# A change to a kernel

A Trainium2 kernel in Tile. Each change is traced through the code before it is run; then its result is given, and at the end why.

## The inputs

From the reference program:

~~~python
D_MODEL = 1024
BATCH = 1
SEQ = 2048
DEPTH = 1
DEC_BATCH = 8
DEC_SEQ = 4
PAST_LEN = 16384
PAGE_SIZE = 128
MIX_WIDTH = 2 * D_MODEL
SSD_WIDTH = MIX_WIDTH // 2
SSD_HEAD_DIM = 64
SSD_HEADS = SSD_WIDTH // SSD_HEAD_DIM
SSD_GROUPS = 2
SSD_STATE = 128
SSD_CONV_DIM = SSD_WIDTH + 2 * SSD_GROUPS * SSD_STATE
GDN_WIDTH = MIX_WIDTH - SSD_WIDTH
GDN_HEAD_DIM = 128
GDN_HEADS = GDN_WIDTH // GDN_HEAD_DIM
GDN_KEY_WIDTH = GDN_HEADS * GDN_HEAD_DIM
GDN_CONV_DIM = 2 * GDN_KEY_WIDTH + GDN_WIDTH
CONV_K = 4
CHUNK = 64
NORM_EPS = 1e-6
ADA_DIM = 3 * D_MODEL
IN_SIZES = (SSD_WIDTH, SSD_CONV_DIM, SSD_HEADS, GDN_WIDTH, GDN_CONV_DIM, GDN_HEADS, GDN_HEADS)
IN_DIM = sum(IN_SIZES)
kernel_name = "hymba_ssd_gdn_adaln_step"
_first_inputs = setup_inputs
_narrow_inputs = setup_inputs
~~~

## The kernel

This version passes the check below. Parts that the changes do not touch are left out, as marked.

~~~python
from contextlib import ExitStack
import concourse.bass as bass
import concourse.tile as tile
from concourse import mybir
from concourse._compat import with_exitstack
F32 = mybir.dt.float32
F32R = mybir.dt.float32r
AF = mybir.ActivationFunctionType
ALU = mybir.AluOpType
X = mybir.AxisListType.X
P = 128
DM = 1024
SEQ = 2048
KD = 8
T = 512
NPC = SEQ // T
NC = T // P
NS = 32
SP = 1
# ... lines 20 to 26 stand in the diff
    return ap.to_broadcast(shape)
@with_exitstack
# ... lines 29 to 35 stand in the diff
    v, s, g, pe = nc.vector, nc.scalar, nc.gpsimd, nc.tensor
    cnt = [0]
    def nm(t):
        cnt[0] += 1
        return f"{t}_{cnt[0]}"
    def mk(pool, shape, tag, dt=F32):
        return pool.tile(shape, dt, tag=tag, name=nm(tag))
    const = ctx.enter_context(tc.tile_pool(name="const", bufs=1))
    dram = ctx.enter_context(tc.tile_pool(name="dram", bufs=1, space=bass.MemoryType.DRAM))
    ps1 = ctx.enter_context(tc.tile_pool(name="ps1", bufs=1, space=bass.MemoryType.PSUM))
    ps2 = ctx.enter_context(tc.tile_pool(name="ps2", bufs=2, space=bass.MemoryType.PSUM))
    ps3 = ctx.enter_context(tc.tile_pool(name="ps3", bufs=3, space=bass.MemoryType.PSUM))
    def psum(tag):
        pool = {"ip": ps3, "ch": ps2, "bk": ps2}.get(tag, ps1)
        return pool.tile([P, 512], F32, tag=tag, name=nm("p" + tag))
    mixd = dram.tile([SEQ + NS, 2 * DM], F32, name="mixd")
    gated = dram.tile([9, DM], F32, name="gated")
    zsd = dram.tile([NS, 2 * DM], F32, name="zsd")
    cs = const.tile([P, 616], F32, name="cs")
    nc.sync.dma_start(cs[:], cst)
    ident = cs[:, 0:128]
    tri = cs[:, 128:256]
    lmask = cs[:, 256:384]
    lid = cs[:, 384:512]
    tri_s = cs[0:NS, 512:544]
# ... lines 61 to 71 stand in the diff
    nc.sync.dma_start(rw[:], rows.partition_broadcast(P))
    ones = const.tile([P, P], F32, name="ones")
    g.memset(ones[:], 1.0)
    mhalf = const.tile([P, 8], F32, name="mhalf")
    g.memset(mhalf[:], -0.5)
    def rsq(out, in_):
        n = in_.shape[0]
# ... lines 79 to 128 stand in the diff
    sg = keep.tile([P, 8, P], F32, name="sg")
    g.memset(sg[:], 0.0)
    hs = keep.tile([P, 2, 512], F32, name="hs")
    g.memset(hs[:], 0.0)
    dtx = keep.tile([P, NC, 64], F32, name="dtx")
    dt2 = keep.tile([P, NC, 64], F32, name="dt2")
    p1x = keep.tile([P, NC, 64], F32, name="p1x")
    p2x = keep.tile([P, NC, 64], F32, name="p2x")
    dfs = [keep.tile([P, NC, P], F32, name=f"df{i}") for i in range(2)]
    for t in (dtx, dt2, p1x, p2x, *dfs):
        g.memset(t[:], 0.0)
    def split(hi, lo, src):
# ... lines 141 to 184 stand in the diff
            ht = mk(b2, [P, 4, P], "th")
            hv = ht[:].rearrange("p a b -> p (a b)")[:, 0:KD * NS]
            h4 = hv.rearrange("p (k b t) -> p k b t", k=KD, b=NB)
            v.tensor_tensor(h4, pt[:, 0:KD * NS].rearrange("p (k b t) -> p k b t", k=KD, b=NB),
                            _bc(s1[:, :, 1:9], [P, KD, NB, 4]), ALU.mult)
            v.tensor_tensor(h4, h4, _bc(mod[:, 0:8, 1:9], [P, KD, NB, 4]), ALU.add)
            split(hhi[:, :, T:T + NS], hlo[:, :, T:T + NS], hv.rearrange("p (k t) -> p k t", k=KD))
# ... lines 192 to 199 stand in the diff
    def gate_set(n, m, raw, tril, allones):
        def t(tag, w=24):
            return mk(b1, [P, w, m], f"g{m}_" + tag)[0:n]
        rt = raw.rearrange("p c h -> p h c")
        u = t("u")
        v.tensor_tensor(u, rt[:, 0:24, :], _bc(gbias[0:n], [n, 24, m]), ALU.add)
# ... lines 206 to 208 left out
        s.activation(e, au, AF.Exp, scale=-1.0)
# ... lines 210 to 221 left out
        sp = mk(b2 if m > 1 else const, [P, 24, m], f"g{m}_sp")[0:n]
        v.scalar_tensor_tensor(sp, u, 0.0, e, ALU.max, ALU.add)
        be = mk(b2 if m > 1 else const, [P, 8, m], f"g{m}_be")[0:n]
        s.activation(be, rt[:, 24:32, :], AF.Tanh, scale=0.5)
        v.tensor_scalar(be, be, 0.5, 0.5, ALU.mult, ALU.add)
        ag = t("ln")
        v.tensor_tensor(ag, sp, _bc(nega[0:n], [n, 24, m]), ALU.mult)
        agf = ag.rearrange("p h c -> p (h c)")
        pc = psum("bk")
# ... lines 231 to 233 left out
        gc = mk(b2 if m > 1 else const, [P, 24, m], f"g{m}_gc")[0:n]
        gcf = gc.rearrange("p h c -> p (h c)")
        v.tensor_copy(gcf, pc[0:n, 0:w24])
        ec = mk(b2 if m > 1 else const, [P, 24, m], f"g{m}_ec")[0:n]
        s.activation(ec, gc, AF.Exp)
        ed = mk(b2 if m > 1 else const, [P, 24, m], f"g{m}_ed")[0:n]
        edf = ed.rearrange("p h c -> p (h c)")
        v.tensor_tensor(edf, pc[0:n, 128:128 + w24], gcf, ALU.subtract)
        s.activation(ed, ed, AF.Exp)
        nec = mk(b2 if m > 1 else const, [P, 8, m], f"g{m}_nec")[0:n]
        v.tensor_scalar(nec, ec[:, 16:24, :], -1.0, None, ALU.mult)
        d = dict(n=n, m=m, sp=sp, be=be, gc=gc, ec=ec, ed=ed, nec=nec, ag=ag)
        if m > 1:
            et = mk(b2 if m > 1 else const, [P, 24, m], f"g{m}_et")[0:n]
            s.activation(et.rearrange("p h c -> p (h c)"), pc[0:n, 128:128 + w24], AF.Exp)
# ... lines 249 to 255 stand in the diff
        d["rd"] = rd
        return d
# ... lines 258 to 274 stand in the diff
            v.tensor_copy(raw[0:NS, NC, :], pt[0:NS, 128:160])
        state[p] = gate_set(P, NC, raw[:, 0:NC, :], tri, ones[:])
        if p == SP:
            state["s"] = gates_s(raw[0:NS, NC:NC + 1, :])
    def gates_s(raw):
        d = gate_set(NS, 1, raw, tri_s, blk_s)
        agb = mk(b1, [P, 24, NB], "gs_agb")[0:NS]
        v.tensor_tensor(agb, _bc(d["ag"][:, :, 0], [NS, 24, NB]), bm_s.unsqueeze(1).to_broadcast([NS, 24, NB]),
                        ALU.mult)
        pc = psum("bk")
        pe.matmul(pc[:, 0:24 * NB], ones[0:NS, :], agb.rearrange("p h b -> p (h b)"), start=True, stop=True)
        et = const.tile([P, 24, NB], F32, name="gs_et")
# ... lines 287 to 302 left out
    def load_w(n, sl):
        raw = mk(xr, [P, KD * P], "xin")[:].rearrange("p (k c) -> p k c", k=KD)
        nc.sync.dma_start(raw, w_in[n])
        s.copy(whi[:, sl], raw)
        g.tensor_tensor(wlo[:, sl], raw, whi[:, sl], ALU.subtract)
    def halo_terms(t0, n):
        hc = mk(b2, [P, 6, 3], "hc")
        tm = mk(b2, [P, 6, 2], "hct")
        sh = [P, n, 3]
# ... lines 312 to 318 left out
    def conv_tile(n, p, ci, hc, znext):
        sl = slot(False, znext)
        load_w(n, sl)
        lh, ll = (lambda k: whi[:, sl, k, :]), (lambda k: wlo[:, sl, k, :])
# ... lines 323 to 329 left out
        for c0, w, nb in parts:
# ... lines 331 to 349 left out
        th = mk(b2, [P, 4, P], "th")
# ... lines 351 to 354 left out
    def z_pair(n, p, mcol):
# ... lines 356 to 358 left out
        rh, rl = (lambda k: whi[:, sl:sl + 2, k, :]), (lambda k: wlo[:, sl:sl + 2, k, :])
        zt = mk(b4, [P, NC, 256], "z")
        for q in range(NC // 2):
            pp = psum("ip")
            for i in range(2):
                cols = slice((q * 2 + i) * P, (q * 2 + i + 1) * P)
                mm3(pp[:, i * 256:(i + 1) * 256].rearrange("p (a b) -> p a b", a=2), lambda k: hhi[:, k, cols],
                    lambda k: hlo[:, k, cols], rh, rl)
            th = mk(b2, [P, 4, P], "th")
            thf = th[:].rearrange("p a b -> p (a b)")
            s.activation(thf, pp[:], AF.Tanh, scale=0.5)
            v.scalar_tensor_tensor(zt[:, q * 2:q * 2 + 2, :].rearrange("p a b -> p (a b)"), thf, 1.0, pp[:],
                                   ALU.add, ALU.mult)
        if p == SP:
            pp = psum("ip")
            cols = slice(T, T + NS)
            mm3(pp[0:NS, 0:256].rearrange("p (a b) -> p a b", a=2), lambda k: hhi[:, k, cols],
                lambda k: hlo[:, k, cols], rh, rl)
            th = mk(b2, [P, 4, P], "th")
            thf = th[:].rearrange("p a b -> p (a b)")
            s.activation(thf[0:NS, 0:256], pp[0:NS, 0:256], AF.Tanh, scale=0.5)
# ... lines 380 to 383 left out
    def gdn_b1(h, p, G, qT, kT, vT):
        st = dict(h=h, p=p, G=G, qT=qT, kT=kT, vT=vT)
        hh = 16 + h
        eb = mk(b1, [P, NC, P], "E")
        nc.sync.dma_start(eb[:].rearrange("p c t -> p (c t)"),
                          G["rd"][hh * NC:(hh + 1) * NC, :].rearrange("c t -> (c t)").partition_broadcast(P))
        qd = mk(b3, [P, NC, P], "qd")
        s.activation(qd[:], eb[:], AF.Exp)
        g.tensor_tensor(eb[:], eb[:], _bc(G["gc"][:, hh, :], [P, NC, P]), ALU.subtract)
        g.affine_select(eb[:], eb[:], pattern=[[0, NC], [1, P]], compare_op=ALU.is_ge, fill=-1e30, base=0,
# ... lines 394 to 408 stand in the diff
        g.tensor_tensor(rk[:], n2[:, NC:], ri[:, NC:], ALU.mult)
        cj = mk(b4, [P, NC], "cj")
        g.tensor_tensor(cj[:], ri[:, NC:], ri[:, NC:], ALU.mult)
        g.tensor_tensor(cj[:], cj[:], G["be"][:, h, :], ALU.mult)
        sq_ = mk(b4, [P, NC], "sqs")
        g.tensor_scalar(sq_[:], ri[:, 0:NC], float(P) ** -0.5, None, ALU.mult)
        st["cj"], st["s"], st["rk"] = cj, sq_, rk
        U = mk(b2, [P, NC, P], "U")
        A = mk(b3, [P, NC, P], "A")
        for c2 in range(NC // 2):
            pk = psum("bk")
            for i in range(2):
                c = c2 * 2 + i
                ksl = kT[:, c * P:(c + 1) * P]
                pe.matmul(pk[:, i * 256:i * 256 + 128], ksl, ksl, start=True, stop=True)
                pe.matmul(pk[:, i * 256 + 128:i * 256 + 256], ksl, qT[:, c * P:(c + 1) * P], start=True, stop=True)
            for i in range(2):
                c = c2 * 2 + i
                v.scalar_tensor_tensor(U[:, c, :], pk[:, i * 256:i * 256 + 128], cj[:, c:c + 1], eb[:, c, :],
                                       ALU.mult, ALU.mult)
            v.tensor_tensor(A[:, c2 * 2:c2 * 2 + 2, :],
                            pk[:].rearrange("p (c i t) -> p c i t", c=2, i=2)[:, :, 1, :],
                            eb[:, c2 * 2:c2 * 2 + 2, :], ALU.mult)
        st["A"], st["U"] = A, U
        ud = dram.tile([4, NC, 32, 32], F32, name=nm("ud"))
        for b in range(4):
            nc.sync.dma_start(ud[b].rearrange("c j i -> j c i"), U[32 * b:32 * b + 32, :, 32 * b:32 * b + 32])
        st["ud"] = ud
        g.tensor_tensor(qd[:].rearrange("p c t -> p (c t)"), qd[:].rearrange("p c t -> p (c t)"), qT[:], ALU.mult)
# ... lines 438 to 444 stand in the diff
        nc.sync.dma_start(ulf[:], ud[:].rearrange("b c j i -> (b c) (j i)").partition_broadcast(8))
        nc.sync.dma_start(dl[:], ud[:].rearrange("b c (r g) i -> g (b c) r i", g=8))
        dlf = dl[:].rearrange("p r i -> p (r i)")
        v.tensor_tensor(dlf, dlf, lmask, ALU.mult)
        for m in range(1, 31):
            r = (m + 7) // 8
            w = 31 - m
            v.tensor_tensor(tmp[:, 0:r, 0:w], _bc(dl[:, 0:r, m], [P, r, w]),
                            ul[:, m, m + 1:32].unsqueeze(1).to_broadcast([P, r, w]), ALU.mult)
            v.tensor_tensor(dl[:, 0:r, m + 1:32], dl[:, 0:r, m + 1:32], tmp[:, 0:r, 0:w], ALU.subtract)
        v.tensor_tensor(dlf, dlf, lid, ALU.add)
        dd = dram.tile([4, NC, 32, 32], F32, name=nm("dd"))
        nc.sync.dma_start(dd[:].rearrange("b c (r g) i -> g (b c) r i", g=8), dl[:])
# ... lines 458 to 480 stand in the diff
        v.transpose(dt2[32:64, :, 32:64], df[32:64, :, 32:64])
        pw = psum("bk")
        for c in range(NC):
            pe.matmul(pw[:, c * 64:(c + 1) * 64], U[:, c, :], dtx[:, c, :], start=True, stop=True)
        pwv = pw[:, 0:NC * 64].rearrange("p (c n) -> p c n", c=NC)
        v.tensor_copy(p1x[32:64, :, 0:32], pwv[32:64, :, 0:32])
        s.copy(p1x[96:128, :, 32:64], pwv[96:128, :, 32:64])
        pz = psum("bk")
# ... lines 489 to 496 left out
        pw = psum("bk")
        for c in range(NC):
            pe.matmul(pw[:, c * 64:(c + 1) * 64], U[:, c, :], dt2[:, c, :], start=True, stop=True)
        s.copy(p2x[64:128], pw[64:128, 0:NC * 64].rearrange("p (c n) -> p c n", c=NC))
        pz = psum("bk")
# ... lines 502 to 505 left out
        st["df"] = df
    def out_coef(st_s, ss, n, m, pool):
        a = mk(pool, [P, m], "oa")[0:n]
        g.tensor_tensor(a, st_s, st_s, ALU.mult)
        g.tensor_tensor(a, a, ss, ALU.mult)
        g.tensor_scalar(a, a, 1.0 / P, EPS, ALU.mult, ALU.add)
# ... lines 512 to 516 left out
    def gdn_chain(st, zt, zc):
        h, p, G = st["h"], st["p"], st["G"]
        hh = 16 + h
        S = sg[:, h, :]
        po = psum("o")
        for c in range(NC):
            cs_ = slice(c * P, (c + 1) * P)
            p1 = psum("ch")
            pe.matmul(p1[:, 0:P], st["kT"][:, cs_], S, start=True, stop=True)
            pe.matmul(po[:, cs_], st["qd"][:, c, :], S, start=True, stop=False)
            xx = mk(b2, [P, P], "xx")
            v.scalar_tensor_tensor(xx[:], p1[:, 0:P], G["nec"][:, h, c:c + 1], st["vs"][:, c, :], ALU.mult, ALU.add)
            p2 = psum("ch")
            pe.matmul(p2[:, 0:P], st["df"][:, c, :], xx[:], start=True, stop=True)
            vp = mk(b2, [P, P], "vp")
            s.mul(vp[:], p2[:, 0:P], st["cj"][:, c:c + 1])
            p3 = psum("ch")
            pe.matmul(p3[:, 0:P], st["kd"][:, c, :], vp[:], start=True, stop=True)
            pe.matmul(po[:, cs_], st["A"][:, c, :], vp[:], start=False, stop=True)
            v.scalar_tensor_tensor(S, S, G["et"][:, hh, c:c + 1], p3[:, 0:P], ALU.mult, ALU.add)
        ss = mk(b2, [P, NC], "oss")
        jk = mk(b1, [P, P], "xjk")
        for c in range(NC):
            s.activation(jk[:], po[:, c * P:(c + 1) * P], AF.Square, accum_out=ss[:, c:c + 1])
        co = out_coef(st["s"][:], ss[:], P, NC, b2)
        mx = st["qd"]
# ... lines 543 to 545 left out
        nc.sync.dma_start(mixd[p * T:(p + 1) * T, DM + h * P:DM + (h + 1) * P].rearrange("(c t) d -> t c d", t=P),
                          mx[:])
    def ssd_out(n, py, poff, xD, ec, z0, z1, rows_, gi, p1, p2):
        t = mk(p1, [P, 512], "st")[0:n]
        v.tensor_tensor(t.rearrange("p (h d) -> p h d", h=8), poff.rearrange("p (h d) -> p h d", h=8),
                        _bc(ec, [n, 8, 64]), ALU.mult)
        g.tensor_tensor(t, t, xD, ALU.add)
        v.tensor_tensor(t, t, py, ALU.add)
# ... lines 554 to 565 stand in the diff
    def ssd_chunks(gi, p, G, xT, BT, CT, zts):
        h8 = slice(gi * 8, gi * 8 + 8)
        H = hs[:, gi, :]
        rv = G["rd"][:].rearrange("(h c) t -> h c t", c=NC)
        for c in range(NC):
            cs_ = slice(c * P, (c + 1) * P)
            psc = psum("ch")
            pe.matmul(psc[:, 0:P], BT[:, cs_], CT[:, cs_], start=True, stop=True)
            pe.transpose(psc[:, P:2 * P], BT[:, cs_], ident)
            sct = mk(b1, [P, 2, P], "sct")
            s.copy(sct[:].rearrange("p a b -> p (a b)"), psc[:, 0:2 * P])
            gms = []
            for q in range(2):
                L = mk(b3, [P, 4, P], "L")
                nc.sync.dma_start(L[:], rv[gi * 8 + q * 4:gi * 8 + q * 4 + 4, c, :].partition_broadcast(P))
                g.tensor_tensor(L[:], L[:], _bc(G["gc"][:, gi * 8 + q * 4:gi * 8 + q * 4 + 4, c], [P, 4, P]),
                                ALU.subtract)
# ... lines 583 to 585 left out
                v.tensor_tensor(L[:], sct[:, 0:1, :].to_broadcast([P, 4, P]), L[:], ALU.mult)
                gms.append(L)
            px = psum("ch")
            for i in range(4):
                pe.transpose(px[:, i * P:(i + 1) * P], xT[i][:, cs_], ident)
            pxv = px[:].rearrange("p (h d) -> p h d", h=8)
            xdt = mk(b1, [P, 512], "xdt")
            xdv = xdt[:].rearrange("p (h d) -> p h d", h=8)
            v.tensor_tensor(xdv, pxv, _bc(G["sp"][:, h8, c], [P, 8, 64]), ALU.mult)
            xD = mk(b1, [P, 512], "xD")
            v.tensor_tensor(xD[:].rearrange("p (h d) -> p h d", h=8), pxv, _bc(dskip[:, h8], [P, 8, 64]), ALU.mult)
            xdd = mk(b1, [P, 512], "xdd")
            g.tensor_tensor(xdd[:].rearrange("p (h d) -> p h d", h=8), xdv, _bc(G["ed"][:, h8, c], [P, 8, 64]),
                            ALU.mult)
# ... lines 600 to 630 left out
        hc = halo_terms(3 * h, 3)
# ... lines 632 to 635 left out
    def ssd_a(p, gi):
        hc = halo_terms(24 + 6 * gi, 6)
        wn = zw["s", gi]
        cvs = [conv_tile(n, p, 24 + 6 * gi + i, hc[:, i, :], i == 5)
               for i, n in enumerate((wn + 2, wn + 5, wn + 6, wn + 7, wn + 8, wn + 9))]
        z = [z_pair(wn + 3 * i, p, gi * 512 + i * 256) for i in range(2)]
        sts["s", p, gi] = z, cvs
    def ssd_c(p, gi):
        z, cvs = sts.pop(("s", p, gi))
        ssd_chunks(gi, p, state[p], cvs[0:4], cvs[4], cvs[5], z)
    NU = NPC * 8
    LA = 3
    pend = []
    for i in range(-LA, NU):
        if i >= 0:
            gdn_c(i)
        for f in pend:
            f()
        pend = []
        if 0 <= i + 2 < NU:
            u = i + 2
            sts[u] = gdn_b1(u % 8, u // 8, state[u // 8], *sts[u])
        if 0 <= i + 1 < NU:
            gdn_b2(sts[i + 1])
        if 0 <= i + 2 < NU:
            gdn_lanes(sts[i + 2])
# ... lines 662 to 710 stand in the diff
            kk = k0 + k
            pe.transpose(pt[:, k * P:k * P + n], mx[0:n, kk * P:(kk + 1) * P], ident[0:n, 0:n])
        mh = mk(c3, [P, 4, P], "mh", F32R)
        ml = mk(c3, [P, 4, P], "ml", F32R)
        ptv = pt[:].rearrange("p (k t) -> p k t", k=4)[:, :, 0:n]
        s.copy(mh[:, :, 0:n], ptv)
        v.tensor_tensor(ml[:, :, 0:n], ptv, mh[:, :, 0:n], ALU.subtract)
        for k in range(4):
# ... lines 719 to 725 stand in the diff
        nc.sync.dma_start(mx[0:n, 0:w], mixd[r0:r0 + n, q * 512:q * 512 + w])
        return mx
# ... lines 728 to 734 stand in the diff
        v.tensor_tensor(xt, y, xt, ALU.add)
        ss = mk(c2, [P, 1], "ss2")[0:n]
        s.activation(y, xt, AF.Square, accum_out=ss)
        m = mk(c2, [P, 1], "mm2")[0:n]
        v.tensor_scalar(m, ss, 1.0 / DM, EPS, ALU.mult, ALU.add)
        r = mk(c2, [P, 1], "rr2")[0:n]
        rsq(r, m)
# ... lines 742 to 756 stand in the diff
            if q % 2 == 0:
# ... lines 758 to 766 stand in the diff
        rt = mk(s1p, [P, n, NB, 7], "srt")
        h3 = mk(s1p, [P, n, NB, 3], "sh3")
        nc.sync.dma_start(h3[:], hist[:, t0 * 24:(t0 + n) * 24].rearrange("p (t b r) -> p t b r", t=n, b=NB))
        g.tensor_copy(rt[:, :, :, 0:3], h3[:])
        nc.sync.dma_start(u[:], sraw[:, t0:t0 + n, :].rearrange("p n (b t) -> p n b t", b=NB))
        g.tensor_copy(rt[:, :, :, 3:7], u[:])
        h3 = mk(s1p, [P, n, NB, 3], "sh3")
        g.tensor_copy(h3[:], rt[:, :, :, 4:7])
        nc.sync.dma_start(conv_s[:, t0 * 24:(t0 + n) * 24].rearrange("p (t b r) -> p t b r", t=n, b=NB), h3[:])
        wv = cw[:, t0:t0 + n, :]
        sh = [P, n, NB, 4]
        g.tensor_tensor(u[:], rt[:, :, :, 0:4], _bc(wv[:, :, 0], sh), ALU.mult)
        for k in range(1, 4):
            g.tensor_tensor(tm[:], rt[:, :, :, k:k + 4], _bc(wv[:, :, k], sh), ALU.mult)
            g.tensor_tensor(u[:], u[:], tm[:], ALU.add)
        g.tensor_tensor(u[:], u[:], _bc(cb[:, t0:t0 + n], sh), ALU.add)
# ... lines 783 to 785 left out
    def decay_s(h0, n, G):
        es = mk(s1p, [P, n, NS], "ses%d" % n)[0:NS]
        nc.sync.dma_start(es, G["rd"][h0:h0 + n, :].partition_broadcast(NS))
        v.tensor_tensor(es, es, _bc(G["gc"][:, h0:h0 + n, 0], [NS, n, NS]), ALU.subtract)
        v.tensor_tensor(es, es, neg_s.unsqueeze(1).to_broadcast([NS, n, NS]), ALU.min)
        s.activation(es, es, AF.Exp)
        return es
    def gdn_sample(h, G):
        hh = 16 + h
        es = decay_s(hh, 1, G)[:, 0, :]
        cv = conv_s_tiles(3 * h, 3)
        wk1 = mk(s1p, [P, 4, P], "xdt")[0:NS]
        wk2 = mk(s1p, [P, 4, P], "xdd")[0:NS]
        qT, kT, vT = cv[:, 0, :], cv[:, 1, :], cv[:, 2, :]
        sq = mk(s1p, [P, T], "sth")
# ... lines 801 to 804 left out
        n2 = mk(s2p, [P, 2], "n2s")[0:NS]
# ... lines 806 to 812 left out
        g.tensor_tensor(cj, cj, G["be"][:, h, :], ALU.mult)
        sc_ = mk(s2p, [P, 1], "sqss")[0:NS]
        g.tensor_scalar(sc_, ri[:, 0:1], float(P) ** -0.5, None, ALU.mult)
        pt = psum("bk")
# ... lines 817 to 820 left out
        kd = wk1[:, 0, :]
        v.tensor_scalar(kd, pt[0:NS, 0:P], G["ed"][:, hh, :], None, ALU.mult)
        vs = wk1[:, 1, :]
# ... lines 824 to 849 left out
        for i in range(3):
            p2 = psum("bk")
# ... lines 852 to 861 left out
        ss = mk(s2p, [P, 1], "sssq")[0:NS]
        s.activation(qs, ot, AF.Square, accum_out=ss)
# ... lines 864 to 879 left out
    def ssd_sample(gi, G):
        h8 = slice(gi * 8, gi * 8 + 8)
        es = decay_s(gi * 8, 8, G)
        cv = conv_s_tiles(24 + 6 * gi, 6)
        BT, CT = cv[:, 4, :], cv[:, 5, :]
        pt = psum("bk")
# ... lines 886 to 894 left out
        v.tensor_tensor(xdd.rearrange("p (h d) -> p h d", h=8), xdv, _bc(G["ed"][:, h8, 0], [NS, 8, 64]), ALU.mult)
# ... lines 896 to 902 left out
        py = psum("o")
# ... lines 904 to 917 left out
        for b in range(NB):
            hb = mk(s3p, [P, 512], "L")
# ... lines 920 to 929 left out
        ssd_out(NS, py[0:NS, :], poff[0:NS, :], xD, G["ec"][:, h8, 0], zt[:, 0:256], zt[:, 256:512],
                slice(SEQ, SEQ + NS), gi, s1p, s2p)
    extra = [lambda h=h: gdn_sample(h, state["s"]) for h in range(8)]
    extra += [lambda gi=gi: ssd_sample(gi, state["s"]) for gi in range(2)]
    for t in range(G0, SEQ // P):
        if extra:
            extra.pop(0)()
        out_tile(t * P, P, gp[:], x_p[t * P:(t + 1) * P], y_p[t * P:(t + 1) * P])
    out_tile(SEQ, NS, gsm[:], x_s, y_s)
_OUTS = [
    ("y_p", (SEQ, DM)), ("y_s", (NS, DM)), ("conv_p", (P, NT * 3)), ("ssm_p", (P, 1024)), ("gdn_p", (P, 1024)),
    ("conv_s", (P, NT * NB * 3)), ("ssm_s", (2, NB, P, 512)), ("gdn_s", (8, 2, P, 4, P)),
]
def _layout(inp):
    import numpy as np
    a = {k: np.asarray(val) for k, val in inp.items()}
    c = np.ascontiguousarray
    w = a["w_in"][0]
    zs, xo, bo, co, do, zg, qo, ko, vo, ao = 0, 1024, 2048, 2304, 2560, 2576, 3600, 4624, 5648, 6672
    offs = []
    for pr in range(4):
# ... lines 951 to 953 left out
        if pr % 2 == 1:
            gi = pr // 2
            for i in (0, 1):
                offs += [zs + gi * 512 + i * 256, zs + gi * 512 + i * 256 + 128, xo + gi * 512 + i * 128]
            offs += [xo + gi * 512 + i * 128 for i in (2, 3)]
            offs += [bo + gi * 128, co + gi * 128]
# ... lines 960 to 967 stand in the diff
    for gi in range(2):
        tiles += [("s", gi * 512 + i * 128) for i in range(4)]
        tiles += [("s", 1024 + gi * 128), ("s", 1280 + gi * 128)]
    cwt = {"g": a["gdn_conv_w"][0], "s": a["ssd_conv_w"][0]}
    taps = np.stack([cwt[k][:, o:o + P].T for k, o in tiles], axis=1).reshape(P, -1)
# ... lines 973 to 979 stand in the diff
    c_t = c(cc.T.reshape(KD, P, 9).transpose(1, 0, 2))
    hst = {"g": a["state_gdn_conv"][0], "s": a["state_ssd_conv"][0]}
    hist = c(np.stack([hst[k][:, :, o:o + P].transpose(2, 0, 1) for k, o in tiles], axis=1).reshape(P, -1))
    h0 = c(a["state_ssm"][0].reshape(NB, 2, 512, P).transpose(1, 0, 3, 2))
    s0 = c(a["state_gdn"][0].reshape(2, 4, 8, P, P).transpose(2, 0, 3, 1, 4))
    f = np.float32
    i = np.arange(P)
    cst = np.zeros((P, 616), f)
    cst[:, 0:128] = np.eye(P)
    cst[:, 128:256] = i[:, None] <= i[None, :]
    grp = i // 16
    rr = np.arange(4)[None, :, None] * 8 + grp[:, None, None]
    ii = np.arange(32)[None, None, :]
    cst[:, 256:384] = -(ii > rr).astype(f).reshape(P, -1)
    cst[:, 384:512] = (ii == rr).astype(f).reshape(P, -1)
    j = np.arange(NS)
    same = j[:, None] // 4 == j[None, :] // 4
    caus = same & (j[:, None] <= j[None, :])
    cst[0:NS, 512:544] = caus
# ... lines 999 to 1005 stand in the diff
    import numpy as np
    c = np.ascontiguousarray
    cp = r["conv_p"].reshape(P, NT, 1, 3)
    csm = r["conv_s"].reshape(P, NT, NB, 3)
    def conv(t, nb):
        og = np.zeros((1, nb, 3, 3072), np.float32)
        os_ = np.zeros((1, nb, 3, 1536), np.float32)
        for n, (k, o) in enumerate(tiles):
# ... lines 1014 to 1016 left out
    ss, gs_ = conv(csm, NB)
    ssm_p = c(r["ssm_p"].T.reshape(1, 1, 16, 64, P))
    gdn_p = c(r["gdn_p"].reshape(P, 8, P).transpose(1, 0, 2).reshape(1, 1, 8, P, P))
    ssm_s = c(r["ssm_s"].transpose(1, 0, 3, 2).reshape(1, NB, 16, 64, P))
    gdn_s = c(r["gdn_s"].transpose(1, 3, 0, 2, 4).reshape(1, NB, 8, P, P))
    return (r["y_p"].reshape(1, SEQ, DM), r["y_s"].reshape(NB, 4, DM), sp, ssm_p, gp_, gdn_p, ss, ssm_s, gs_, gdn_s)
def kernel(**inputs):
# ... lines 1024 to 1029 left out
    arr, tiles = _layout(inputs)
    arrays, args = {}, []
    for name, a in arr.items():
        arrays[f"in_{name}"] = a
        args.append(nc.dram_tensor(f"in_{name}", a.shape, _mybir.dt.from_np(a.dtype), kind="ExternalInput").ap())
    for name, shape in _OUTS:
        args.append(nc.dram_tensor(f"out_{name}", shape, _mybir.dt.from_np(_np.dtype("float32")),
# ... lines 1037 to 1041 left out
~~~

## The check

Each version is built for the chip and then run in the instruction-level simulator with its race detector on. The run must end, and the outputs must be finite and agree with the reference within bounds. A version can fail by a data race, a semaphore race, a deadlock, NaN or inf, wrong values, a read of memory that it has not written, or a refusal by the build. The simulator fills memory that was never written with NaN and refuses most reads of bytes that still belong to an earlier tile. Tile gives a tile its slot at its first write; tiles of one tag take their slots in the order in which the code first writes them, while other ready work may be reordered; a deadlock over slots is found when the kernel is built.

## Change 1, to the kernel above

~~~diff
--- before.py
+++ after.py
@@ -20,7 +20,7 @@
 NB = 8
 EPS = 1e-6
 NT = 36
-SPOS = (3, 7)
+SPOS = [(3, 7), (3, 7), (3, 7), (6, 7)]
 def _bc(ap, shape):
     while len(ap.shape) < len(shape):
         ap = ap.unsqueeze(len(ap.shape))
@@ -29,7 +29,7 @@
 def hymba_step_kernel(
     ctx: ExitStack,
     tc: tile.TileContext,
-    x_p, x_s, c_t, w_ada, w_in, w_gate, w_out, vecs, rows, fnw, hist, h0_ssm, s0_gdn, cst,
+    x_p, x_pT, x_s, c_t, w_ada, b_ada, w_in, w_gate, w_out, vecs, rows, fnw, hist, h0_ssm, s0_gdn, cst,
     y_p, y_s, conv_p, ssm_p, gdn_p, conv_s, ssm_s, gdn_s,
 ):
     nc = tc.nc
@@ -61,11 +61,10 @@
     blk_s = cs[0:NS, 544:576]
     neg_s = cs[0:NS, 576:608]
     bm_s = cs[0:NS, 608:616]
-    vec = const.tile([P, 228], F32, name="vec")
+    vec = const.tile([P, 204], F32, name="vec")
     nc.sync.dma_start(vec[:], vecs)
     nw = vec[:, 0:8]
-    bada = vec[:, 8:32]
-    mixw = vec[:, 32:48]
+    mixw = vec[:, 8:24]
     ct = const.tile([P, KD, 9], F32, name="ct")
     nc.sync.dma_start(ct[:], c_t)
     rw = const.tile([P, 64], F32, name="rw")
@@ -79,50 +78,58 @@
         g.tensor_tensor(out, in_, mhalf[0:n, 0:in_.shape[1]], ALU.pow)
     cw = const.tile([P, NT, 4], F32, name="cw")
     cb = const.tile([P, NT], F32, name="cb")
-    v.tensor_scalar(cw[:], vec[:, 48:192].rearrange("p (t k) -> p t k", k=4), 0.5, None, ALU.mult)
-    v.tensor_scalar(cb[:], vec[:, 192:228], 0.5, None, ALU.mult)
+    v.tensor_scalar(cw[:], vec[:, 24:168].rearrange("p (t k) -> p t k", k=4), 0.5, None, ALU.mult)
+    v.tensor_scalar(cb[:], vec[:, 168:204], 0.5, None, ALU.mult)
     gbias = rw[:, 0:24]
     dskip = rw[:, 48:64]
     nega = const.tile([P, 24], F32, name="nega")
     s.activation(nega[:], rw[:, 24:48], AF.Exp)
     v.tensor_scalar(nega[:], nega[:], -1.0, None, ALU.mult)
-    mod = const.tile([P, 24, 9], F32, name="mod")
+    mod = const.tile([P, KD, 9], F32, name="mod")
     s1 = const.tile([P, KD, 9], F32, name="s1")
     ph1 = ctx.enter_context(ExitStack())
+    hw = ph1.enter_context(tc.tile_pool(name="hw", bufs=1))
+    xr = ph1.enter_context(tc.tile_pool(name="xr", bufs=2))
     keep = ph1.enter_context(tc.tile_pool(name="keep", bufs=1))
     b1 = ph1.enter_context(tc.tile_pool(name="b1", bufs=1))
     b2 = ph1.enter_context(tc.tile_pool(name="b2", bufs=2))
     b3 = ph1.enter_context(tc.tile_pool(name="b3", bufs=3))
     b4 = ph1.enter_context(tc.tile_pool(name="b4", bufs=4))
-    xr = ph1.enter_context(tc.tile_pool(name="xr", bufs=2))
-    cvp = ph1.enter_context(tc.tile_pool(name="cvp", bufs=12))
+    cvp = ph1.enter_context(tc.tile_pool(name="cvp", bufs=16))
     th9 = keep.tile([P, KD, 9], F32, name="th9")
     sc = keep.tile([P, KD, 9], F32, name="sc")
     s.activation(th9[:], ct[:], AF.Tanh, scale=0.5)
     v.tensor_scalar(sc[:], ct[:], 0.5, None, ALU.mult)
     v.scalar_tensor_tensor(sc[:], th9[:], 1.0, sc[:], ALU.add, ALU.mult)
-    def ada(tiles, j0, n):
+    def ada(j, pool, tag, kn):
+        brow = mk(b1, [P, T], "sq")[0:9]
+        nc.sync.dma_start(brow, b_ada[j * 512:(j + 1) * 512].partition_broadcast(9))
         pa = psum("bk")
-        for j in tiles:
-            raw = mk(xr, [P, KD * P], "xin")[:].rearrange("p (k c) -> p k c", k=KD)
-            nc.sync.dma_start(raw, w_ada[j])
-            for k in range(KD):
-                pe.matmul(pa[:, (j - j0) * 9:(j - j0 + 1) * 9], raw[:, k, :], sc[:, k, :],
-                          start=(k == 0), stop=(k == KD - 1))
-        v.tensor_tensor(mod[:, j0:j0 + n, :], pa[:, 0:n * 9].rearrange("p (j c) -> p j c", c=9),
-                        _bc(bada[:, j0:j0 + n], [P, n, 9]), ALU.add)
-    whi = keep.tile([P, 3, KD, P], F32R, name="whi")
-    wlo = keep.tile([P, 3, KD, P], F32R, name="wlo")
-    ada(range(16), 0, 16)
-    v.scalar_tensor_tensor(s1[:], mod[:, 8:16, :], 1.0, _bc(nw, [P, KD, 9]), ALU.add, ALU.mult)
-    hhi = keep.tile([P, KD, T + NS], F32R, name="hhi")
-    hlo = keep.tile([P, KD, T + NS], F32R, name="hlo")
+        for k in range(KD):
+            if k % kn == 0:
+                raw = mk(pool, [P, kn * 512], tag)[:].rearrange("p (k c) -> p k c", k=kn)
+                nc.sync.dma_start(raw, w_ada[:, k:k + kn, j * 512:(j + 1) * 512])
+            pe.matmul(pa[0:9, :], sc[:, k, :], raw[:, k % kn, :], start=(k == 0), stop=(k == KD - 1))
+        rowt = mk(b2, [P, 4, P], "th")[:].rearrange("p a b -> p (a b)")[0:9]
+        v.tensor_tensor(rowt, pa[0:9, :], brow, ALU.add)
+        return rowt
+    def ada_cols(j, dst):
+        rowt = ada(j, cvp, "cv", 1)
+        pt = psum("o")
+        for k in range(4):
+            pe.transpose(pt[:, k * 9:(k + 1) * 9], rowt[:, k * P:(k + 1) * P], ident[0:9, 0:9])
+        v.tensor_copy(dst, pt[:, 0:36].rearrange("p (k c) -> p k c", c=9))
+    def ada_half(hb):
+        ks = slice(hb * 4, hb * 4 + 4)
+        ada_cols(hb, mod[:, ks, :])
+        ada_cols(2 + hb, s1[:, ks, :])
+        v.scalar_tensor_tensor(s1[:, ks, :], s1[:, ks, :], 1.0, _bc(nw[:, ks], [P, 4, 9]), ALU.add, ALU.mult)
+    whi = hw.tile([P, 3, KD, P], F32R, name="whi")
+    wlo = hw.tile([P, 3, KD, P], F32R, name="wlo")
+    hhi = hw.tile([P, KD, T + NS], F32R, name="hhi")
+    hlo = hw.tile([P, KD, T + NS], F32R, name="hlo")
     wghi = keep.tile([P, KD, 32], F32R, name="wghi")
     wglo = keep.tile([P, KD, 32], F32R, name="wglo")
-    wg = mk(xr, [P, KD * P], "xin")[:, 0:KD * 32].rearrange("p (k c) -> p k c", k=KD)
-    nc.sync.dma_start(wg, w_gate)
-    s.copy(wghi[:], wg)
-    v.tensor_tensor(wglo[:], wg, wghi[:], ALU.subtract)
     halo = keep.tile([P, NT, 3], F32, name="halo")
     g.memset(halo[:], 0.0)
     sraw = dram.tile([P, NT, NS], F32, name="sraw")
@@ -141,44 +148,55 @@
         s.copy(hi, src)
         v.tensor_tensor(lo, src, hi, ALU.subtract)
     def rstd(ssq, n, scale):
-        m = mk(b2, [P, 1], "m1")
-        v.tensor_scalar(m[0:n], ssq, scale, EPS, ALU.mult, ALU.add)
-        r = mk(b2, [P, 1], "r1")
-        rsq(r[0:n], m[0:n])
-        return r[0:n]
-    def norm_in(src, n):
-        xt = mk(xr, [P, DM], "xin")
+        w = ssq.shape[1]
+        m = mk(b2, [P, NC], "m1")[0:n, 0:w]
+        v.tensor_scalar(m, ssq, scale, EPS, ALU.mult, ALU.add)
+        r = mk(b2, [P, NC], "r1")[0:n, 0:w]
+        rsq(r, m)
+        return r
+    def load_wg():
+        wg = mk(xr, [P, KD * P], "xin")[:, 0:KD * 32].rearrange("p (k c) -> p k c", k=KD)
+        nc.sync.dma_start(wg, w_gate)
+        split(wghi[:], wglo[:], wg)
+    def row_stats(src, n, ss, pool, tag):
+        xt = mk(pool, [P, DM], tag)
         nc.sync.dma_start(xt[0:n], src)
-        ssq = mk(b2, [P, 2], "ssq2")
+        sh = mk(b2, [P, 2], "ssq2")
         for i in range(2):
             jk = mk(b1, [P, 512], "xsq", mybir.dt.bfloat16)
-            s.activation(jk[0:n], xt[0:n, i * 512:(i + 1) * 512], AF.Square, accum_out=ssq[0:n, i:i + 1])
-        ssum = mk(b2, [P, 1], "ssq")
-        v.tensor_tensor(ssum[0:n], ssq[0:n, 0:1], ssq[0:n, 1:2], ALU.add)
-        r = rstd(ssum[0:n], n, 1.0 / DM)
-        v.tensor_scalar(xt[0:n], xt[0:n], r, None, ALU.mult)
+            s.activation(jk[0:n], xt[0:n, i * 512:(i + 1) * 512], AF.Square, accum_out=sh[0:n, i:i + 1])
+        v.tensor_tensor(ss, sh[0:n, 0:1], sh[0:n, 1:2], ALU.add)
         return xt
+    stats = {}
+    def stat_tile(p, tt, pool, tag):
+        if tt == 0:
+            stats[p] = mk(b1, [P, NC], "xss")
+        t0 = p * T + tt * P
+        row_stats(x_p[t0:t0 + P], P, stats[p][:, tt:tt + 1], pool, tag)
+    def stat_row(p):
+        r = rstd(stats[p][:], P, 1.0 / DM)
+        rd = dram.tile([NC, P], F32, name=nm("rd"))
+        nc.sync.dma_start(rd[:].rearrange("c p -> p c"), r)
+        rb = mk(b1, [P, T], "sq")
+        nc.sync.dma_start(rb[:], rd[:].rearrange("c p -> (c p)").partition_broadcast(P))
+        stats[p] = rb
     def build_h(p):
-        for tt in range(NC):
-            t0 = p * T + tt * P
-            xt = norm_in(x_p[t0:t0 + P], P)
-            for hb in range(2):
-                pt = psum("ip")
-                for k in range(4):
-                    pe.transpose(pt[:, k * P:(k + 1) * P], xt[:, (hb * 4 + k) * P:(hb * 4 + k + 1) * P], ident)
-                ht = mk(b2, [P, 4, P], "th")
-                for k in range(4):
-                    kk = hb * 4 + k
-                    if k % 2 == 0:
-                        v.tensor_scalar(ht[:, k, :], pt[:, k * P:(k + 1) * P], s1[:, kk, 0:1], mod[:, kk, 0:1],
-                                        ALU.mult, ALU.add)
-                    else:
-                        s.activation(ht[:, k, :], pt[:, k * P:(k + 1) * P], AF.Identity, bias=mod[:, kk, 0:1],
-                                     scale=s1[:, kk, 0:1])
-                cols = slice(tt * P, (tt + 1) * P)
-                split(hhi[:, hb * 4:hb * 4 + 4, cols], hlo[:, hb * 4:hb * 4 + 4, cols], ht[:])
+        rb = stats[p]
+        for kp in range(KD // 2):
+            if p == 0 and kp % 2 == 0:
+                ada_half(kp // 2)
+            xk = mk(xr, [P, 2, T], "xin")
+            nc.sync.dma_start(xk[:], x_pT[:, 2 * kp:2 * kp + 2, p * T:(p + 1) * T])
+            (g if kp < 2 else v).tensor_tensor(xk[:], xk[:], rb[:].unsqueeze(1).to_broadcast([P, 2, T]), ALU.mult)
+            for i in range(2):
+                k = 2 * kp + i
+                s.activation(hhi[:, k, 0:T], xk[:, i, :], AF.Identity, bias=mod[:, k, 0:1], scale=s1[:, k, 0:1])
+                v.tensor_scalar(xk[:, i, :], xk[:, i, :], s1[:, k, 0:1], mod[:, k, 0:1], ALU.mult, ALU.add)
+                v.tensor_tensor(hlo[:, k, 0:T], xk[:, i, :], hhi[:, k, 0:T], ALU.subtract)
         if p == SP:
-            xt = norm_in(x_s, NS)
+            ss = mk(b2, [P, 1], "ssq")[0:NS]
+            xt = row_stats(x_s, NS, ss, xr, "xin")
+            v.tensor_scalar(xt[0:NS], xt[0:NS], rstd(ss, NS, 1.0 / DM), None, ALU.mult)
             pt = psum("ip")
             for k in range(KD):
                 pe.transpose(pt[:, k * NS:(k + 1) * NS], xt[0:NS, k * P:(k + 1) * P], ident[0:NS, 0:NS])
@@ -192,8 +210,8 @@
     def mm3(out, lh, ll, rh, rl):
         n = 3 * KD
         i = 0
-        for a, b in ((lh, rh), (lh, rl), (ll, rh)):
-            for k in range(KD):
+        for k in range(KD):
+            for a, b in ((lh, rh), (lh, rl), (ll, rh)):
                 pe.matmul(out, a(k), b(k), start=(i == 0), stop=(i == n - 1))
                 i += 1
     state = {}
@@ -249,7 +267,7 @@
             d["et"] = et
         pt = psum("bk")
         pe.transpose(pt[0:w24, 0:n], gcf, ident[0:n, 0:n])
-        rowt = mk(b2, [P, T], "th")
+        rowt = mk(b1, [P, T], "sq")
         v.tensor_copy(rowt[0:w24, 0:n], pt[0:w24, 0:n])
         rd = dram.tile([w24, n], F32, name=nm("rowsd"))
         nc.sync.dma_start(rd[:], rowt[0:w24, 0:n])
@@ -258,17 +276,21 @@
     def gates(p):
         n = T + (NS if p == SP else 0)
         parts = [(0, n)] if n <= 512 else [(0, n // 2), (n // 2, n - n // 2)]
-        gr = mk(xr, [P, DM], "xin")[0:32]
+        gr = mk(b1, [P, T], "sq")[0:32]
+        grs = mk(b1, [P, NS], "grs")[0:32]
         for c0, w in parts:
             pg = psum("ip")
             mm3(pg[0:32, 0:w], lambda k: wghi[:, k, :], lambda k: wglo[:, k, :],
                 lambda k: hhi[:, k, c0:c0 + w], lambda k: hlo[:, k, c0:c0 + w])
-            s.copy(gr[:, c0:c0 + w], pg[0:32, 0:w])
+            wp = min(w, T - c0)
+            s.copy(gr[:, c0:c0 + wp], pg[0:32, 0:wp])
+            if wp < w:
+                s.copy(grs, pg[0:32, wp:w])
         pt = psum("bk")
         for c in range(NC):
             pe.transpose(pt[:, c * 32:(c + 1) * 32], gr[:, c * P:(c + 1) * P], ident[0:32, 0:32])
         if p == SP:
-            pe.transpose(pt[0:NS, 128:160], gr[:, T:T + NS], ident[0:32, 0:32])
+            pe.transpose(pt[0:NS, 128:160], grs, ident[0:32, 0:32])
         raw = mk(b1, [P, NC + 1, 32], "g_raw")
         v.tensor_copy(raw[:, 0:NC], pt[:, 0:NC * 32].rearrange("p (c h) -> p c h", h=32))
         if p == SP:
@@ -394,15 +416,21 @@
                         channel_multiplier=-1)
         s.activation(eb[:], eb[:], AF.Exp)
         st["qd"] = qd
-        pn = psum("bk")
-        for i, t in enumerate((qT, kT)):
-            sq = mk(b1, [P, T], "sq")
-            s.activation(sq[:], t[:], AF.Square)
+        n2 = mk(b3, [P, 2 * NC], "n2")
+        kd = mk(b3, [P, NC, P], "kd")
+        for i, t in ((1, kT), (0, qT)):
+            pt = psum("bk")
             for c in range(NC):
-                pe.matmul(pn[:, i * NC + c:i * NC + c + 1], sq[:, c * P:(c + 1) * P], ones[:, 0:1],
-                          start=True, stop=True)
-        n2 = mk(b3, [P, 2 * NC], "n2")
-        v.tensor_scalar(n2[:], pn[:, 0:2 * NC], EPS, None, ALU.add)
+                pe.transpose(pt[:, c * P:(c + 1) * P], t[:, c * P:(c + 1) * P], ident)
+            for c in range(NC):
+                jk = mk(b1, [P, P], "njk", mybir.dt.bfloat16)
+                s.activation(jk[:], pt[:, c * P:(c + 1) * P], AF.Square,
+                             accum_out=n2[:, i * NC + c:i * NC + c + 1])
+            if i == 1:
+                v.tensor_tensor(kd[:], pt[:].rearrange("p (c t) -> p c t", c=NC),
+                                _bc(G["ed"][:, hh, :], [P, NC, P]), ALU.mult)
+        st["kd"] = kd
+        v.tensor_scalar(n2[:], n2[:], EPS, None, ALU.add)
         ri = mk(b3, [P, 2 * NC], "ri")
         rsq(ri[:], n2[:])
         rk = mk(b3, [P, NC], "rk")
@@ -438,7 +466,7 @@
         return st
     def gdn_lanes(st):
         ud = st["ud"]
-        ulf = mk(b2, [P, 1024], "ul")
+        ulf = mk(b1, [P, 1024], "ul")
         ul = ulf[:].rearrange("p (j i) -> p j i", j=32)
         dl = mk(b2, [P, 4, 32], "dl")
         tmp = mk(b2, [P, 4, 32], "tl")
@@ -458,23 +486,17 @@
         st["dd"] = dd
     def gdn_b2(st):
         h, G, U = st["h"], st["G"], st["U"]
-        kT, vT = st["kT"], st["vT"]
-        hh = 16 + h
+        vT = st["vT"]
         df = dfs[hp_count[0] % 2]
         hp_count[0] += 1
         for b in range(4):
             nc.sync.dma_start(df[32 * b:32 * b + 32, :, 32 * b:32 * b + 32], st["dd"][b].rearrange("c j i -> j c i"))
         pt = psum("bk")
         for c in range(NC):
-            pe.transpose(pt[:, c * P:(c + 1) * P], kT[:, c * P:(c + 1) * P], ident)
-        kd = mk(b2, [P, NC, P], "kd")
-        v.tensor_tensor(kd[:], pt[:].rearrange("p (c t) -> p c t", c=NC), _bc(G["ed"][:, hh, :], [P, NC, P]), ALU.mult)
-        pt = psum("bk")
-        for c in range(NC):
             pe.transpose(pt[:, c * P:(c + 1) * P], vT[:, c * P:(c + 1) * P], ident)
-        vs = mk(b2, [P, NC, P], "vs")
+        vs = mk(b1, [P, NC, P], "vs")
         v.tensor_tensor(vs[:], pt[:].rearrange("p (c t) -> p c t", c=NC), _bc(st["rk"][:], [P, NC, P]), ALU.mult)
-        st["kd"], st["vs"] = kd, vs
+        st["vs"] = vs
         v.transpose(dtx[0:32, :, 0:32], df[0:32, :, 0:32])
         v.transpose(dtx[64:96, :, 32:64], df[64:96, :, 64:96])
         v.transpose(dt2[0:32, :, 0:32], df[0:32, :, 0:32])
@@ -554,12 +576,12 @@
         y = t
         v.tensor_tensor(y[:, 0:256], t[:, 0:256], z0, ALU.mult)
         v.tensor_tensor(y[:, 256:512], t[:, 256:512], z1, ALU.mult)
-        ss = mk(p2, [P, 1], "ssq")[0:n]
-        jk = mk(p1, [P, 512], "xsq", mybir.dt.bfloat16)[0:n]
+        ss = mk(p2, [P, 1], "yss")[0:n]
+        jk = mk(p1, [P, 512], "yjk", mybir.dt.bfloat16)[0:n]
         s.activation(jk, y, AF.Square, accum_out=ss)
-        m = mk(p2, [P, 1], "m1")[0:n]
+        m = mk(p2, [P, 1], "ym")[0:n]
         v.tensor_scalar(m, ss, 0.25 / 512, EPS, ALU.mult, ALU.add)
-        r = mk(p2, [P, 1], "r1")[0:n]
+        r = mk(p2, [P, 1], "yr")[0:n]
         rsq(r, m)
         v.tensor_scalar(y, y, r, 0.5, ALU.mult, ALU.mult)
         nc.sync.dma_start(mixd[rows_, gi * 512:(gi + 1) * 512], y)
@@ -662,49 +684,58 @@
         u = i + LA
         if u < NU:
             p, h = divmod(u, 8)
+            if u == 0:
+                for tt in range(NC):
+                    stat_tile(0, tt, b4, "z")
+                stat_row(0)
             if h == 0:
                 build_h(p)
             gdn_a(u, h % 2 == 1)
+            if u == 0:
+                load_wg()
             if h == 0:
                 gates(p)
             if h % 2 == 1:
                 gdn_z(p, h // 2)
-            if h in SPOS:
-                gi = SPOS.index(h)
-                ssd_a(p, gi)
-                pend.append(lambda p=p, gi=gi: ssd_c(p, gi))
+            for gi in range(2):
+                if SPOS[p][gi] == h:
+                    ssd_a(p, gi)
+                    pend.append(lambda p=p, gi=gi: ssd_c(p, gi))
+            if p + 1 < NPC and 2 <= h < 2 + NC:
+                stat_tile(p + 1, h - 2, xr, "xin")
+                if h == 1 + NC:
+                    stat_row(p + 1)
         if i == 4:
-            ada(range(16, 24), 16, 8)
+            for j in range(2):
+                nc.sync.dma_start(gated[:, j * 512:(j + 1) * 512], ada(4 + j, xr, "xin", 2))
     for f in pend:
         f()
     nc.sync.dma_start(conv_p, halo[:].rearrange("p t r -> p (t r)"))
     nc.sync.dma_start(ssm_p, hs[:].rearrange("p a b -> p (a b)"))
     nc.sync.dma_start(gdn_p, sg[:].rearrange("p a b -> p (a b)"))
-    gs = mk(b1, [P, DM], "ul")
-    for hb in range(2):
-        pt = psum("bk")
-        for k in range(4):
-            pe.transpose(pt[0:9, k * P:(k + 1) * P], mod[:, 16 + hb * 4 + k, :], ident)
-        v.tensor_copy(gs[0:9, hb * 512:(hb + 1) * 512], pt[0:9, :])
-    nc.sync.dma_start(gated[:], gs[0:9, :])
     ph1.close()
-    wo = ctx.enter_context(tc.tile_pool(name="wo", bufs=1))
-    c2 = ctx.enter_context(tc.tile_pool(name="c2", bufs=2))
-    c3 = ctx.enter_context(tc.tile_pool(name="c3", bufs=3))
-    wohi = wo.tile([P, 16, DM], F32R, name="wohi")
-    wolo = wo.tile([P, 16, DM], F32R, name="wolo")
-    fw = wo.tile([P, DM], F32, name="fw")
+    def pool2(name, bufs):
+        return ctx.enter_context(tc.tile_pool(name=name, bufs=bufs, reuse_waits="tile"))
+    c2 = pool2("c2", 2)
+    c3 = pool2("c3", 3)
+    wo = pool2("wo", 1)
+    wohi, wolo = [], []
+    for k in range(16):
+        wohi.append(wo.tile([P, DM], F32R, name=f"wohi{k}"))
+        wolo.append(wo.tile([P, DM], F32R, name=f"wolo{k}"))
+    w1 = pool2("w1", 1)
+    gp = w1.tile([P, DM], F32, name="gp")
+    nc.sync.dma_start(gp[:], gated[0, :].partition_broadcast(P))
+    fw = w1.tile([P, DM], F32, name="fw")
     nc.sync.dma_start(fw[:], fnw.partition_broadcast(P))
-    gp = wo.tile([P, DM], F32, name="gp")
-    nc.sync.dma_start(gp[:], gated[0, :].partition_broadcast(P))
-    gsm = wo.tile([NS, DM], F32, name="gsm")
+    gsm = w1.tile([NS, DM], F32, name="gsm")
     for b in range(NB):
         nc.sync.dma_start(gsm[b * 4:(b + 1) * 4, :], gated[1 + b, :].partition_broadcast(4))
-    def load_wo(pool, k):
-        raw = mk(pool, [P, DM], "oraw")
+    def load_wo(k):
+        raw = mk(c2, [P, DM], "x2")
         nc.sync.dma_start(raw[:], w_out[k * P:(k + 1) * P, :])
         v.tensor_scalar(raw[:], raw[:], mixw[:, k:k + 1], None, ALU.mult)
-        split(wohi[:, k, :], wolo[:, k, :], raw[:])
+        split(wohi[k][:], wolo[k][:], raw[:])
     def out_quarter(n, pos, q, mx, k0):
         pt = psum("ch")
         for k in range(4):
@@ -719,7 +750,7 @@
             for hb in range(2):
                 ns_ = slice(hb * 512, (hb + 1) * 512)
                 for j, (a, b) in enumerate(((mh, wohi), (mh, wolo), (ml, wohi))):
-                    pe.matmul(pos[hb][0:n, :], a[:, k, 0:n], b[:, q * 4 + k, ns_],
+                    pe.matmul(pos[hb][0:n, :], a[:, k, 0:n], b[q * 4 + k][:, ns_],
                               start=(q == 0 and k == 0 and j == 0), stop=(q == 3 and k == 3 and j == 2))
     def load_mx(r0, n, q, w):
         mx = mk(c2, [P, DM], "mx2")
@@ -728,7 +759,7 @@
     def out_end(n, pos, gate, xsrc, ydst):
         xt = mk(c2, [P, DM], "x2")[0:n]
         nc.sync.dma_start(xt, xsrc)
-        y = mk(wo, [P, DM], "y2")[0:n]
+        y = mk(w1, [P, DM], "y2")[0:n]
         for hb in range(2):
             ns_ = slice(hb * 512, (hb + 1) * 512)
             v.tensor_tensor(y[:, ns_], pos[hb][0:n, :], gate[:, ns_], ALU.mult)
@@ -742,15 +773,14 @@
         v.scalar_tensor_tensor(xt, xt, r, fw[0:n], ALU.mult, ALU.mult)
         nc.sync.dma_start(ydst, xt)
     G0 = 3
-    with tc.tile_pool(name="orw", bufs=2) as orw:
-        accs = [[psum("ip"), psum("ip")], [psum("ip"), psum("bk")], [psum("bk"), psum("o")]]
-        for q in range(4):
-            for k in range(4):
-                load_wo(orw, q * 4 + k)
-            for t in range(G0):
-                out_quarter(P, accs[t], q, load_mx(t * P, P, q, 512), 0)
+    accs = [[psum("ip"), psum("ip")], [psum("ip"), psum("bk")], [psum("bk"), psum("o")]]
+    for q in range(4):
+        for k in range(4):
+            load_wo(q * 4 + k)
         for t in range(G0):
-            out_end(P, accs[t], gp[:], x_p[t * P:(t + 1) * P], y_p[t * P:(t + 1) * P])
+            out_quarter(P, accs[t], q, load_mx(t * P, P, q, 512), 0)
+    for t in range(G0):
+        out_end(P, accs[t], gp[:], x_p[t * P:(t + 1) * P], y_p[t * P:(t + 1) * P])
     def out_tile(r0, n, gate, xsrc, ydst):
         pos = [psum("ip"), psum("ip")]
         for q in range(4):
@@ -758,9 +788,9 @@
                 mx = load_mx(r0, n, q, 1024)
             out_quarter(n, pos, q, mx, q % 2 * 4)
         out_end(n, pos, gate, xsrc, ydst)
-    s1p = ctx.enter_context(tc.tile_pool(name="s1p", bufs=1))
-    s2p = ctx.enter_context(tc.tile_pool(name="s2p", bufs=2))
-    s3p = ctx.enter_context(tc.tile_pool(name="s3p", bufs=3))
+    s1p = pool2("s1p", 1)
+    s2p = pool2("s2p", 2)
+    s3p = pool2("s3p", 3)
     def conv_s_tiles(t0, n):
         u = mk(s1p, [P, n, NB, 4], "su")
         tm = mk(s1p, [P, n, NB, 4], "stm")
@@ -960,8 +990,7 @@
     w3 = w.reshape(KD, P, -1)
     w_in = c(np.stack([w3[:, :, o:o + P].transpose(1, 0, 2) for o in offs]))
     w_gate = c(np.concatenate([w3[:, :, do:do + 16], w3[:, :, ao:ao + 16]], axis=2).transpose(1, 0, 2))
-    wa = a["w_ada"][0].reshape(KD, P, 24, P)
-    w_ada = c(wa.transpose(2, 1, 0, 3))
+    w_ada = c(a["w_ada"][0].reshape(KD, P, 3 * DM).transpose(1, 0, 2))
     tiles = []
     for h in range(8):
         tiles += [("g", h * 128), ("g", 1024 + h * 128), ("g", 2048 + h * 128)]
@@ -973,7 +1002,7 @@
     zero = np.zeros(P, np.float32)
     bias = np.stack([zero if k == "g" else a["ssd_conv_b"][0][o:o + P] for k, o in tiles], axis=1)
     mixw = np.concatenate([a["ssd_norm_w"][0].reshape(8, P)] + [a["gdn_norm_w"]] * 8).T
-    vecs = c(np.concatenate([a["norm_w"][0].reshape(8, P).T, a["b_ada"][0].reshape(24, P).T, mixw, taps, bias], axis=1))
+    vecs = c(np.concatenate([a["norm_w"][0].reshape(8, P).T, mixw, taps, bias], axis=1))
     rows = c(np.concatenate([a["ssd_dt_bias"][0], a["gdn_dt_bias"][0], a["ssd_a_log"][0], a["gdn_a_log"][0],
                              a["ssd_d"][0]]))
     cc = np.concatenate([a["c_prompt"], a["c_sample"]])
@@ -999,7 +1028,8 @@
     cst[0:NS, 544:576] = same
     cst[0:NS, 576:608] = np.where(caus, 0, -1e30)
     cst[0:NS, 608:616] = j[:, None] // 4 == np.arange(NB)[None, :]
-    return dict(x_p=c(a["x_prompt"][0]), x_s=c(a["x_sample"].reshape(NS, DM)), c_t=c_t, w_ada=w_ada, w_in=w_in,
+    x_pT = c(a["x_prompt"][0].T.reshape(KD, P, SEQ).transpose(1, 0, 2))
+    return dict(x_p=c(a["x_prompt"][0]), x_pT=x_pT, x_s=c(a["x_sample"].reshape(NS, DM)), c_t=c_t, w_ada=w_ada, b_ada=c(a["b_ada"][0]), w_in=w_in,
                 w_gate=w_gate, w_out=c(a["w_out"][0]), vecs=vecs, rows=rows, fnw=c(a["final_norm_w"]), hist=hist,
                 h0_ssm=h0, s0_gdn=s0, cst=cst), tiles
 def _unlayout(r, tiles):
~~~

### Trace

**Step 1. Inventory, in diff order.**
- `SPOS` becomes a per-prompt-piece list; SSD units start at h = 3 and 7, for p = 3 at 6 and 7.
- The signature gains `x_pT` and `b_ada`.
- `vec` shrinks from 228 to 204 columns; `mixw` is now 8:24, taps 24:168, bias 168:204.
- `mod` is now [P, 8, 9]. `cvp` goes from 12 to 16 bufs.
- `ada` is rewritten: `brow` uses b1 tag "sq", `pa` uses "bk", `raw` uses a passed pool, `rowt` uses b2 "th". `ada_cols` transposes through psum "o"; `ada_half` fills `mod` and `s1`.
- `whi`, `wlo`, `hhi`, `hlo` move to `hw`. The load of `wg` moves into `load_wg`.
- `rstd` is widened. `row_stats`, `stat_tile` and `stat_row` are new; `stat_row` puts `rb` in b1 "sq".
- `build_h` reads `x_pT` into xr "xin" and multiplies it by `rb`.
- `mm3` swaps its loops.
- `gate_set` puts `rowt` in b1 "sq". `gates` puts `gr` in b1 "sq" and adds `grs`.
- `gdn_b1` takes norms from transposes through "bk" and builds `kd` in b3. `ul` and `vs` go to b1.
- `ssd_out` tags become "yss", "yjk", "ym", "yr".
- The main loop adds stat calls, `load_wg`, and `ada(4 + j, xr, "xin", 2)` at i == 4.
- Phase 2 uses `pool2`, 16 separate `wohi`/`wolo` tiles, and no `orw`.
- The host layout changes for `w_ada`, `vecs`, `x_pT`, `b_ada`.

**Step 2. Host layout of the vectors.** The widths are 8 + 16 + 36·4 + 36 = 8 + 16 + 144 + 36 = 204. The slices 0:8, 8:24, 24:168 and 168:204 match this order. `w_ada` is [P, 8, 3072], and `[:, k:k + kn, j * 512:(j + 1) * 512]` for j = 0..5 stays inside 3072. j = 0,1 feed `mod`, j = 2,3 feed `s1` (`ada_cols(2 + hb, ...)`), j = 4,5 feed `gated`. That is the old order of tiles 0–7, 8–15, 16–23. The values agree.

**Step 3. `ada` shapes.** `pa[0:9, :]` is 9 partitions by 512 fp32, one full 2 KiB bank, with `sc[:, k, :]` stationary [128, 9] and `raw[:, k % kn, :]` moving [128, 512]. `start` is set at k = 0 and `stop` at k = 7, one group in the bank. The add reads one PSUM input and one SBUF input, which VectorE may do. The transposes write columns k·9 to k·9+9 of "o", 36 columns in all, and the copy reads exactly 0:36.

**Step 4. Who holds the "sq" slot during the first `build_h`?** `b1` has `bufs=1`, so the tag "sq" has one slot. At i = -3, u = 0, so p = 0 and h = 0. The order in code is:
- `stat_tile(0, tt, b4, "z")` for tt = 0..3, filling `stats[0]` ("xss").
- `stat_row(0)`: `rb = mk(b1, [P, T], "sq")`, written by `nc.sync.dma_start(rb[:], rd[:]...partition_broadcast(P))`. `rb` takes the only slot.
- `build_h(0)`: `rb = stats[p]`, then kp = 0 calls `ada_half(0)`, then `ada(0, cvp, "cv", 1)`. That call makes `brow = mk(b1, [P, T], "sq")[0:9]` and writes it with `nc.sync.dma_start(brow, b_ada[...])`.

The slot passes to `brow` only after every reader of `rb`. Those readers are `tensor_tensor(xk[:], xk[:], rb[:].unsqueeze(1)...)` for kp = 0, 1, 2 and 3, all later in the code than this `brow`.

**Step 5. Can reordering rescue it by running all four multiplies before `brow`?** The multiply itself needs only `rb` and the load of `xk`, so kp = 0 can run before `ada`. `xk` is `mk(xr, [P, 2, T], "xin")`, and `xr` has `bufs=2`.
- kp = 0: `xk0` takes slot 0, is loaded and multiplied.
- kp = 1: `xk1` takes slot 1, is loaded and multiplied.

`xk0` is read by `s.activation(hhi[:, k, 0:T], xk[:, i, :], AF.Identity, bias=mod[:, k, 0:1], scale=s1[:, k, 0:1])`. The columns `mod[:, 0:4]` are written by `ada_cols(0, ...)`, whose source is `v.tensor_tensor(rowt, pa[0:9, :], brow, ALU.add)`. Thus:
- that activation waits for `mod`, which waits for `brow`;
- `brow` waits for `rb`'s release;
- `rb`'s release waits for the multiplies of `xk2` and `xk3`.

The cycle is closed.

**Step 6. Could another order of slot grants break it?** `brow` cannot precede `rb` in the slot, since tiles of one tag are first written in code order, and `stat_row(0)` comes before `build_h(p)`. `xk2` cannot use a third "xin" slot. The first `wg` load into "xin" now follows `gdn_a`, so it takes no part. `mod` has no other writer: the previous `ada(range(16), 0, 16)` before the loop was removed. The cycle therefore holds on every schedule. It is strengthened by four `brow` tiles in p = 0, at kp = 0 and kp = 2, two each.

**Step 7. Other "sq" holders.** `stat_row(1)` at u = 5 writes an `rb` read only in `build_h(1)` at u = 8. At i = 4 (u = 7) `ada` writes two more `brow` tiles between these. Their wait ends once `build_h(1)` multiplies. Its "xin" tiles follow the `raw` tiles, which the matmuls free without `brow`. `pa` does hold both "bk" banks meanwhile, which `gdn_b1(7)` also wants. Whether that also closes a cycle depends on the reordering, and the fault of Step 5 comes first anyway.

**Step 8. `gates`.** For p = 1, n = 544, giving parts (0, 272) and (272, 272). Part 0: wp = min(272, 512) = 272. Part 1: wp = min(272, 240) = 240, filling `gr` 272:512, and `grs` gets `pg[0:32, 240:272]`, 32 columns. All of `gr` and `grs` is written before the transposes. `gr` is released before `rowt` of `gate_set` is needed, because the transposes that read `gr` depend on nothing in `rowt`.

**Step 9. `gdn_b1` norms.** Each of i = 1, 0 writes `n2[:, i*4 + c]` for c = 0..3, so all 8 columns are written before `v.tensor_scalar(n2[:], n2[:], EPS, ...)`. `kd` is read by `gdn_chain` through `st["kd"]`, set here. Clean.

**Step 10. `mm3` order and phase 2.** `start` and `stop` follow the counter i = 0 and 23, so accumulation is still one group. `wohi[k][:]` and `b[q * 4 + k][:, ns_]` index the new lists within 0..15. The internals of `reuse_waits="tile"` are not shown.

**Step 11. Space.** `cvp` adds 4 × 2 KiB, while `ul` and `vs` give back 4 KiB and 2 KiB, and `kd` adds 2 KiB. The full total needs left-out lines and cannot be formed.

**Step 12. Weighing.** The single "sq" slot shared by `rb` and `brow`, together with the two "xin" slots, gives a cycle met in the first `build_h(0)`, independent of schedule. Nothing else traced fails earlier. The forecast is that the build reports a slot deadlock.

Verdict before the run: it deadlocks (chance of passing: 3 in 100).

### Result

The version deadlocked.

~~~text
DeadlockException: Deadlock detected!
Tile hc_193_1139 (needed by I-1141, InstTensorTensor from kernel.py::335) is waiting for a slot of tag 'hc' of pool 'b2' (bufs=2); all of that tag's slots are held by hc_139_715, hc_74_366.
Tile hct_292_1769 (needed by I-1771, InstTensorTensor from kernel.py::336) is waiting for a slot of tag 'hct' of pool 'b2' (bufs=2); all of that tag's slots are held by hct_194_1140, hct_271_1532.
Tile xin_72_348 (needed by I-349, InstDMACopy from kernel.py::189) is waiting for a slot of tag 'xin' of pool 'xr' (bufs=2); all of that tag's slots are held by xin_46_259, xin_47_268.
Tile sq_22_188 (needed by I-189, InstDMACopy from kernel.py::106) is waiting for a slot of tag 'sq' of pool 'b1' (bufs=1); all of that tag's slots are held by sq_21_186.
Tile pbk_49_279 (needed by I-282, InstMatmult from kernel.py::112) is waiting for a slot of tag 'bk' of pool 'ps2' (bufs=2); all of that tag's slots are held by pbk_23_190, pbk_35_225.
If the tiles on a line above must be live at the same time, raise bufs= for their tag or give some of them another tag.
  line 1068, in kernel: with _tile.TileContext(nc, schedule_with_timeline_sim=True) as tc:
~~~

## Why change 1 failed

Another version passed the same check. Against the failing version:

~~~diff
--- before.py
+++ after.py
@@ -102,7 +102,7 @@
     v.tensor_scalar(sc[:], ct[:], 0.5, None, ALU.mult)
     v.scalar_tensor_tensor(sc[:], th9[:], 1.0, sc[:], ALU.add, ALU.mult)
     def ada(j, pool, tag, kn):
-        brow = mk(b1, [P, T], "sq")[0:9]
+        brow = mk(b1, [P, NC, P], "E")[:].rearrange("p c t -> p (c t)")[0:9]
         nc.sync.dma_start(brow, b_ada[j * 512:(j + 1) * 512].partition_broadcast(9))
         pa = psum("bk")
         for k in range(KD):
~~~

In `build_h(0)` the kernel waits on itself through two tags, "sq" and "xin".

- `stat_row(0)` puts `rb` in `mk(b1, [P, T], "sq")`, the only slot of that tag (`sq_21`). It is read by the `rb` multiply of all four `kp` trips.
- `ada_half(0)`, called at `kp == 0`, makes `brow` under the same tag (`sq_22`). Its DMA must wait until the last of those multiplies is done.
- Without `brow`, `v.tensor_tensor(rowt, pa[0:9, :], brow, ALU.add)` cannot run, so `mod` and `s1` stay unwritten.
- The `AF.Identity` activations of trips 0 and 1 read them, so `xk` keeps both "xin" slots (likely `xin_46`, `xin_47`).
- The third `xk` (likely `xin_72`) gets no slot. Its multiply never reads `rb`, and `rb` never frees "sq".

Both `pa` tiles of the first half are already written by matmuls, so they keep both "bk" slots (likely `pbk_23`, `pbk_35`), and the third `pa`, `pbk_49`, waits too. The `hc` and `hct` lines are likely downstream.

The repair moves `brow` to tag "E", used otherwise by `eb` in `gdn_b1`, whose first call comes after `build_h(0)`. `brow` no longer waits for `rb`, so this is a cure. The deciding rule, one slot per `bufs` with first writes in code order, comes from the stated check and the message.

On a chip. The build stops while the instructions are being ordered, so no program exists and nothing reaches a chip.

The trace in hindsight. The forecast was right. Steps 4 and 5 decided it: they found `rb` and `brow` in the one "sq" slot and closed the ring through the two "xin" slots and `mod`, as the message prints with `sq_21`, `xin_46` and `xin_47`. The trace did not count the third `pa` waiting for "bk" inside `build_h(0)`, which is a further line of the message but not needed for the ring. Step 7 left open whether the `ada` calls at `i == 4` close a second cycle; the passing version keeps those calls but has `brow` in "E", and it builds, so no such cycle remains there. Whether one existed with "sq" is not run. Step 11 formed no total, since it rested on left-out lines.

To carry over. When a change gives a short-lived tile the tag of a longer-lived one in a one-slot pool, list the readers of the older tile that come later in the code, and check whether any of them needs, through another full tag, a result made from the new tile.
